# A change to a kernel

A Trainium2 kernel in raw Bass. Each change is traced through the code before it is run; then its result is given, and at the end why.

## The inputs

From the reference program:

~~~python
D_MODEL = 1024
BATCH = 1
SEQ = 256
DEPTH = 2
GRID_W = 64
CTX_LEN = 256
N_MOD = 6
RMS_EPS = 1e-6
ML_HEADS = 4
ML_DQK = D_MODEL // 8
ML_DV = D_MODEL // 4
ML_CHUNK = 128
SS_INNER = D_MODEL
SS_HEADDIM = 64
SS_HEADS = SS_INNER // SS_HEADDIM
SS_GROUPS = 2
SS_RPG = SS_HEADS // SS_GROUPS
SS_STATE = 128
SS_CHUNK = 64
SS_CONV_CH = SS_INNER + 2 * SS_GROUPS * SS_STATE
MIX_W = ML_HEADS * ML_DV + SS_INNER
AB_SIZES = (ML_HEADS * ML_DQK, ML_HEADS * ML_DQK, ML_HEADS * ML_DV, ML_HEADS * ML_DV, 4 * ML_HEADS,
            SS_INNER, SS_CONV_CH, 2 * SS_HEADS)
AB_COLS = sum(AB_SIZES)
RW_HEADSZ = 64
RW_HEADS = D_MODEL // RW_HEADSZ
RW_DECAY_LORA = 64
RW_ICLR_LORA = 64
RW_GATE_LORA = 160
RW_GN_EPS = 64e-5
N_EXPERTS = 16
EC_CAPACITY_FACTOR = 2
EXPERT_FF = 11 * D_MODEL // 8
kernel_name = 'hybrid_mlstm_ssd_rwkv7_ec_moe_dit'
~~~

The reference program's inputs, by name, type and shape:

~~~text
x: float32 [1, 256, 1024]
c: float32 [1, 1024]
ctx: float32 [1, 256, 1024]
c_ctx: float32 [1024]
ada_w: float32 [2, 1024, 6144]
ada_b: float32 [2, 6144]
norm_g: float32 [2, 4, 1024]
router_w: float32 [2, 1024, 16]
exp_w1: float32 [2, 16, 1024, 1408]
exp_w3: float32 [2, 16, 1024, 1408]
exp_w2: float32 [2, 16, 1408, 1024]
ab_w_in: float32 [1, 1024, 5680]
ab_w_out: float32 [1, 2048, 1024]
ml_gate_b: float32 [1, 2, 2, 4]
ml_norm_g: float32 [1, 1024]
ss_conv_w: float32 [1, 3, 3, 1536]
ss_conv_b: float32 [1, 1536]
ss_dt_bias: float32 [1, 2, 16]
ss_A_log: float32 [1, 2, 16]
ss_D: float32 [1, 16]
ss_norm_g: float32 [1, 1024]
rw_mu: float32 [1, 6, 1024]
rw_wr: float32 [1, 1024, 1024]
rw_wk: float32 [1, 1024, 1024]
rw_wv: float32 [1, 1024, 1024]
rw_wo: float32 [1, 1024, 1024]
rw_w0: float32 [1, 2, 1024]
rw_w1: float32 [1, 2, 1024, 64]
rw_w2: float32 [1, 2, 64, 1024]
rw_a0: float32 [1, 1024]
rw_a1: float32 [1, 1024, 64]
rw_a2: float32 [1, 64, 1024]
rw_g1: float32 [1, 1024, 160]
rw_g2: float32 [1, 160, 1024]
rw_kk: float32 [1, 1024]
rw_ka: float32 [1, 1024]
rw_rk: float32 [1, 16, 64]
rw_lnx_g: float32 [1, 1024]
rw_lnx_b: float32 [1, 1024]
~~~

## The kernel

This version passes the check below. Parts that the changes do not touch are left out, as marked.

~~~python
from contextlib import ExitStack
import concourse.bass as bass
from concourse import mybir
F32 = mybir.dt.float32
U32 = mybir.dt.uint32
ALU = mybir.AluOpType
ACT = mybir.ActivationFunctionType
AX = mybir.AxisListType
P = 128
D = 1024
DC = D // P
SEG = 256
T = 2 * SEG
# ... lines 14 to 19 left out
SS_H, SS_HD, SS_G, SS_N = 16, 64, 2, 128
SS_HG = SS_H // SS_G
CONV = 1536
CT = CONV // P
GRID = 64
NE, FF, CAP = 16, 1408, 32
# ... lines 26 to 35 left out
class Chain:
    def __init__(self, sem):
        self.sem, self.n, self.base = sem, 0, 0
    def do(self, ins):
        ins.then_inc(self.sem, 1)
        self.n += 1
    def join(self, eng):
        eng.wait_ge(self.sem, self.base + self.n)
    def step(self, eng, ins):
        self.do(ins)
        self.join(eng)
# ... lines 47 to 55 left out
def setup(nc, ctx, a):
# ... lines 57 to 61 left out
    def sem(name):
        g.names += 1
        g.passing.append(nc.alloc_semaphore(f"{name}_{g.names}"))
        return g.passing[-1]
    def place(scope, name, shape, dt=F32):
        g.names += 1
        return scope.enter_context(nc.sbuf_tensor(f"{name}_{g.names}", shape, dt))
    g.sem, g.place = sem, place
    g.dve, g.act, g.pool = Chain(sem("vector_done")), Chain(sem("scalar_done")), Chain(sem("gpsimd_done"))
    g.passing = []
    keep = lambda name, shape, dt=F32: ctx.enter_context(nc.sbuf_tensor(name, shape, dt))
    g.ident = keep("ident", [P, P])
    g.ones = keep("ones", [P, P])
    g.upper = keep("upper", [P, P])
    g.lower = keep("lower", [P, P])
# ... lines 77 to 82 stand in the diff
    g.modp = dram("mod_rows", [2, 2, ADA])
    g.rwk, g.rwv, g.rwr = dram("rwkv_k", [P, DC, T]), dram("rwkv_v", [P, DC, T]), dram("rwkv_r", [P, DC, SEG])
    return g
COL_MOD = (0, 96)
COL_P2, COL_P3, COL_P4 = 192, 304, 424
def mod_col(layer, stream, k, dc):
    return COL_MOD[layer] + stream * 48 + k * 8 + dc
def stage_constants_and_modulation(g):
    nc, a = g.nc, g.a
    HALF = ADA // 2
    RING = 4
    with ExitStack() as ctx:
        sb = lambda name, shape: g.place(ctx, name, shape)
        slab = sb("ada_slab", [P, RING, HALF])
# ... lines 97 to 101 left out
        bias = sb("mod_bias", [96, 2, P])
# ... lines 103 to 105 left out
        s_load, s_slab, s_used, s_mm = g.sem("rows_loaded"), [g.sem(f"slab{i}_loaded") for i in range(RING)], g.sem("slab_used"), g.sem("half_done")
        s_tr, s_trc, s_silu, s_const, s_evict = g.sem("transposed"), g.sem("tr_copied"), g.sem("silu_ready"), g.sem("consts_ready"), g.sem("half_evicted")
        s_raw, s_back, s_fin, s_set, s_rowout = [g.sem("raw_stored_even"), g.sem("raw_stored_odd")], g.sem("raw_back"), g.sem("mod_ready"), g.sem("fills_ready"), g.sem("mod_stored")
        s_one, s_x = g.sem("plus_placed"), g.sem("x_loaded")
        r2, r3, r4 = prow
        with nc.Block() as block:
            @block.sync
            def _(sp):
# ... lines 114 to 132 left out
                for layer in range(2):
                    for half in range(2):
                        for dc in range(DC):
                            if n >= RING:
                                sp.wait_ge(s_used, n - RING + 1)
                            sp.dma_start(slab[:, n % RING, :],
                                         a["ada_w"][layer, dc * P:(dc + 1) * P, half * HALF:(half + 1) * HALF]
                                         ).then_inc(s_slab[n % RING], 16)
                            n += 1
                sp.dma_start(g.x[:, 0:2, :], a["ctx"].rearrange("b (t p) d -> p (b t) d", p=P)).then_inc(s_x, 16)
                sp.dma_start(g.x[:, 2:4, :], a["x"].rearrange("b (t p) d -> p (b t) d", p=P)).then_inc(s_x, 16)
                sp.wait_ge(s_x, 32)
# ... lines 145 to 156 left out
            def _(pe):
# ... lines 158 to 165 left out
                for h in range(4):
                    if h >= 2:
                        pe.wait_ge(s_evict, h - 1)
                    for dc in range(DC):
                        pe.wait_ge(s_slab[n % RING], 16 * (n // RING + 1))
# ... lines 171 to 175 left out
                        mm.then_inc(s_used, 1)
# ... lines 177 to 181 left out
            def _(dve):
# ... lines 183 to 188 left out
                dve.tensor_copy(g.cols[:, COL_P2:COL_P2 + 112], g.ps[5][:, 0:112]).then_inc(s_trc, 1)
                dve.tensor_copy(g.cols[:, COL_P3:COL_P3 + 120], g.ps[6][:, 0:120]).then_inc(s_trc, 1)
                dve.tensor_copy(g.cols[:, COL_P4:COL_P4 + 80], g.ps[7][:, 0:80]).then_inc(s_trc, 1)
                for h in range(4):
                    dve.wait_ge(s_used, DC * (h + 1))
# ... lines 194 to 201 left out
                for layer in range(2):
# ... lines 203 to 210 left out
                    dve.tensor_copy(g.cols[:, COL_MOD[layer]:COL_MOD[layer] + 96], g.ps[4 + layer][:, 0:96]).then_inc(s_trc, 1)
            @block.scalar
            def _(act):
# ... lines 214 to 216 left out
                for layer in range(2):
                    for st in range(2):
                        act.dma_start(bias[48 * st:48 * st + 48, layer, :],
                                      a["ada_b"][layer].rearrange("(r p) -> r p", p=P)).then_inc(s_one, 16)
                        for k, norm in ((1, 0), (4, 2)):
                            act.dma_start(gains[48 * st + 8 * k:48 * st + 8 * k + 16, layer, :],
                                          a["norm_g"][layer, norm:norm + 2].rearrange("k (r p) -> (k r) p", p=P)).then_inc(s_one, 16)
# ... lines 224 to 226 left out
                for h in range(4):
# ... lines 228 to 233 left out
                    if half:
# ... lines 235 to 241 left out
                        act.dma_start(g.modp[layer].rearrange("s (r p) -> (s r) p", p=P), modr[:, :]).then_inc(s_rowout, 16)
                act.wait_ge(s_rowout, 32)
def stage_norm(g, layer, which, t0, ctx):
    nc = g.nc
    nt = NT - t0
    with ExitStack() as own:
        sq = g.place(own, "norm_sq", [P, D])
        s_ss, s_root, s_xn, s_tp, s_ev = (g.sem(n) for n in ("squares_summed", "root_ready", "xn_ready", "xn_transposed", "hT_evicted"))
        ssq = g.small[:, 0:4]
        root = g.small[:, 4:8]
        rstd = g.small[:, 8:12]
        with nc.Block() as block:
            @block.scalar
            def _(act):
# ... lines 256 to 260 left out
                act.activation(root[:, t0:NT], ssq[:, t0:NT], ACT.Sqrt, bias=g.eps[:, 0:1], scale=1.0 / D).then_inc(s_root, 1)
                n = 0
                for dc in range(DC):
                    act.wait_ge(s_tp, dc + 1)
                    for st, lo, hi in ((1, 0, 2 - t0), (0, 2 - t0, nt)):
# ... lines 266 to 268 left out
                        col = mod_col(layer, st, which * 3 + 1, dc)
                        sh = mod_col(layer, st, which * 3, dc)
                        act.activation(g.hT[:, dc, (t0 + lo) * P:(t0 + hi) * P], g.ps[dc % 4][:, lo * P:hi * P],
                                       ACT.Identity, bias=g.cols[:, sh:sh + 1], scale=g.cols[:, col:col + 1]).then_inc(s_ev, 1)
            @block.vector
            def _(dve):
                dve.wait_ge(s_root, 1)
                g.dve.step(dve, dve.reciprocal(rstd[:, t0:NT], root[:, t0:NT]))
                for t in range(t0, NT):
                    dve.tensor_scalar(g.xn[:, t, :], g.x[:, t, :], rstd[:, t:t + 1], None, ALU.mult).then_inc(s_xn, 1)
            @block.tensor
            def _(pe):
                pe.wait_ge(s_xn, nt)
                segs = 2 if t0 == 0 else 1
                for dc in range(DC):
                    if dc >= 4:
                        pe.wait_ge(s_ev, segs * (dc - 3))
                    for t in range(nt):
                        mm = pe.transpose(g.ps[dc % 4][:, t * P:(t + 1) * P], g.xn[:, t0 + t, dc * P:(dc + 1) * P], g.ident[:, :])
                    mm.then_inc(s_tp, 1)
def stage_project(g):
    nc, a = g.nc, g.a
    RING = 2
# ... lines 292 to 294 left out
    with ExitStack() as ctx:
        sb = lambda name, shape: g.place(ctx, name, shape)
# ... lines 297 to 299 left out
        s_w, s_small, s_spread = [g.sem(f"w_slab{i}") for i in range(RING)], g.sem("w_small"), g.sem("w_spread")
        s_mm, s_ev, s_slabfree, s_conv = g.sem("product_ready"), g.sem("product_out"), g.sem("slab_free"), g.sem("convolved")
        with nc.Block() as block:
            @block.sync
            def _(sp):
                for n, (_, c0, _, _) in enumerate(slabs):
                    if n >= RING:
                        sp.wait_ge(s_slabfree, n - RING + 1)
                    sp.dma_start(slab[:, n % RING, :, :], w[0, :, c0:c0 + 512].rearrange("(c p) n -> p c n", p=P)).then_inc(s_w[n % RING], 16)
                    if n == 1:
                        sp.wait_ge(s_spread, 1)
                        cols = lambda c0, m: w[0, :, c0:c0 + m].rearrange("(c p) n -> p c n", p=P)
                        for d in range(2):
                            for f in range(2):
                                sp.dma_start(wg[:, :, 64 * f + 32 * d:64 * f + 32 * d + 4], cols(COL_GATE + 8 * d + 4 * f, 4)).then_inc(s_small, 16)
                            sp.dma_start(wd[:, :, 32 * d:32 * d + 16], cols(COL_DT + 16 * d, 16)).then_inc(s_small, 16)
            @block.tensor
            def _(pe):
# ... lines 318 to 322 left out
                for n, (kind, _, _, _) in enumerate(slabs):
                    pe.wait_ge(s_w[n % RING], 16 * (n // RING + 1))
# ... lines 325 to 368 left out
            def _(dve):
# ... lines 370 to 382 left out
                for j in (0, 2):
                    lo, hi = max(0, 1 - j), min(SEG, SEG + 1 - j)
# ... lines 385 to 388 left out
                rows = SEG // GRID
                grid = lambda x, c: x[:, c, SEG:T].rearrange("p (r w) -> p r w", w=GRID)
                for i in range(3):
                    for j in range(3):
# ... lines 393 to 395 left out
                        lo, hi = max(0, 1 - j), min(GRID, GRID + 1 - j)
# ... lines 397 to 422 left out
def stage_mlstm(g):
    nc, a = g.nc, g.a
    ROW = lambda d, h: 32 * d + h
    FULL = [[[(1, 4)], [(2, 4)], [(3, 4)], []], [[(2, 4)], [(0, 1), (2, 4)], [], [(2, 3)]]]
    SEES = [[[0], [0, 1], [0, 1, 2], [0, 1, 2, 3]], [[0, 1], [1], [0, 1, 2, 3], [0, 1, 3]]]
    with ExitStack() as ctx:
        sb = lambda name, shape: g.place(ctx, name, shape)
        e = sb("ml_weights", [P, 2, NT, T])
        diag = sb("ml_diag", [P, 2, NT, P])
# ... lines 432 to 441 left out
        s_bias, s_zero, s_lin, s_ln, s_rows, s_cols, s_colsc = (g.sem(n) for n in ("gate_bias", "bias_zeroed", "forget_linear", "forget_log", "gate_rows", "gate_cols", "gate_cols_copied"))
        s_enm, s_score, s_bc, s_diag, s_exp, s_w, s_num, s_out = (g.sem(n) for n in ("enm", "scores", "m_spread", "diag_ready", "exp_ready", "weights_ready", "num_ready", "num_out"))
        s_sq, s_rt, s_sig, s_y, s_tp, s_ev = (g.sem(n) for n in ("ml_squares", "ml_root", "ml_sigmoid", "ml_y", "ml_transposed", "ml_evicted"))
        with nc.Block() as block:
# ... lines 446 to 538 left out
            def _(act):
# ... lines 540 to 546 left out
                for u in range(2 * ML_H):
# ... lines 548 to 551 left out
                    for st in range(NT):
                        g.act.do(act.activation(e[:, d, st, st * P:(st + 1) * P], diag[:, d, st, :], ACT.Exp))
                        for lo, hi in FULL[d][st]:
                            g.act.do(act.activation(e[:, d, st, lo * P:hi * P], g.ps[4 + d][:, lo * P:hi * P], ACT.Exp,
                                                    bias=gcol[:, st, ROW(d, h):ROW(d, h) + 1]))
# ... lines 557 to 568 left out
                for c in range(DC):
                    act.wait_ge(s_tp, c + 1)
                    act.activation(g.mixT[:, c, :], g.ps[c % 4][:, :], ACT.Copy, scale=g.cols[:, COL_P4 + c:COL_P4 + c + 1]).then_inc(s_ev, 1)
            @block.tensor
            def _(pe):
# ... lines 574 to 580 left out
                def spread(u):
# ... lines 582 to 585 left out
                    pe.matmul(g.ps[4 + d][:, :], g.ident[:, r:r + 1].broadcast_to([P, P]), negw[:, :], start=True, stop=True).then_inc(s_bc, 1)
                def scores(h):
                    if h:
                        pe.wait_ge(s_w, 2 * h)
# ... lines 590 to 593 left out
                def numerators(u):
                    h, d = u // 2, u % 2
                    pe.wait_ge(s_w, u + 1)
# ... lines 597 to 612 left out
                for c in range(DC):
# ... lines 614 to 618 left out
                    mm.then_inc(s_tp, 1)
def stage_ssd(g):
    nc, a = g.nc, g.a
    HW = SS_HG * SS_HD
    ROW = lambda d, h: 32 * d + h
    ORDER = ((0, 1, 2, 3), (1, 0, 3, 2))
    UNITS = [(d, h) for d in range(2) for h in range(SS_H)]
    with ExitStack() as ctx:
        sb = lambda name, shape: g.place(ctx, name, shape)
# ... lines 628 to 645 left out
        (s_par, s_z, s_abs, s_u, s_ln, s_wend, s_rows, s_col, s_colc, s_einc, s_ae) = (g.sem("ss_" + n) for n in (
            "params", "zeroed", "abs", "one_plus", "log", "wexp", "rows", "cols", "cols_out", "exps", "aend_spread"))
        (s_tp, s_tpv, s_tpa, s_g, s_gm, s_xd, s_yd, s_bc, s_df, s_ex, s_w, s_in, s_out) = (g.sem("ss_" + n) for n in (
            "x_transposed", "x_out_v", "x_out_a", "g_ready", "g_masked", "xdt", "y_init", "acum_spread", "diff", "exp", "weights", "intra", "intra_out"))
        (s_xp, s_loc, s_int, s_h, s_ya, s_silu, s_u2, s_sq, s_n, s_t2, s_e2) = (g.sem("ss_" + n) for n in (
            "xp", "local_state", "inter", "state", "inter_added", "silu", "gated", "squares", "normed", "y_transposed", "y_evicted"))
        with nc.Block() as block:
# ... lines 653 to 660 left out
            def _(dve):
# ... lines 662 to 702 left out
                for k in range(0, 10, 2):
                    dve.wait_ge(s_tp, k + 1)
# ... lines 705 to 716 left out
                def difference(u):
                    d, h = UNITS[u]
                    dve.wait_ge(s_bc, u + 1)
                    if u >= 2:
                        dve.wait_ge(s_w, u - 1)
# ... lines 722 to 739 left out
                spread = lambda x, c, d, gr: x[:, c, ROW(d, SS_HG * gr):ROW(d, SS_HG * gr) + SS_HG].rearrange("p (h o) -> p h o", o=1).broadcast_to([P, SS_HG, SS_HD])
# ... lines 741 to 769 left out
                dve.wait_ge(s_sq, 1)
# ... lines 771 to 776 left out
            def _(act):
# ... lines 778 to 780 left out
                act.activation(one[:, :], one[:, :], ACT.Exp, scale=-1.0).then_inc(s_u, 1)
# ... lines 782 to 784 left out
                for k in range(1, 10, 2):
                    act.wait_ge(s_tp, k + 1)
# ... lines 787 to 789 left out
                act.activation(wend[:, :], wend[:, :], ACT.Exp, scale=-1.0).then_inc(s_wend, 1)
# ... lines 791 to 807 left out
                act.activation(ssq[:, 1, :], ssq[:, 0, :], ACT.Sqrt, bias=g.eps[:, 0:1], scale=1.0 / HW).then_inc(s_sq, 1)
                for c in range(DC):
                    act.wait_ge(s_t2, c + 1)
                    act.activation(g.mixT[:, 8 + c, :], g.ps[c % 4][:, :], ACT.Copy, scale=g.cols[:, COL_P4 + 8 + c:COL_P4 + 9 + c]).then_inc(s_e2, 1)
            @block.gpsimd
            def _(pool):
# ... lines 814 to 822 left out
                for u, (d, h) in enumerate(UNITS):
# ... lines 824 to 826 left out
                    pool.tensor_tensor(w[:, u % 2, :, :], e[:, u % 2, :, :], gm[:, d, h // SS_HG, :, :], ALU.mult).then_inc(s_w, 1)
# ... lines 828 to 838 left out
            def _(pe):
# ... lines 840 to 843 left out
                for k in range(10):
# ... lines 845 to 853 left out
                    mm.then_inc(s_tp, 1)
                pe.wait_ge(s_rows, 1)
                cols = lambda bank, src: [pe.transpose(g.ps[bank][:, 48 * c:48 * c + 48], src[:, c * P:(c + 1) * P], g.ident[0:48, 0:48]) for c in range(NT)][-1]
                cols(5, ac).then_inc(s_col, 1)
                cols(6, g.dt).then_inc(s_col, 1)
                pe.matmul(g.ps[4][:, 0:192], g.ones[0:48, :], bd[:, :, :].rearrange("p c r -> p (c r)"), start=True, stop=True).then_inc(s_ae, 1)
                pe.wait_ge(s_wend, 1)
                cols(7, wend).then_inc(s_col, 1)
                def spread(u):
# ... lines 863 to 868 left out
                    pe.matmul(g.ps[u % 2][:, :], g.ident[:, r:r + 1].broadcast_to([P, P]), acw[:, :], start=True, stop=True).then_inc(s_bc, 1)
# ... lines 870 to 872 left out
                for u, (d, h) in enumerate(UNITS):
                    if u + 1 < len(UNITS):
                        spread(u + 1)
                    pe.wait_ge(s_w, u + 1)
# ... lines 877 to 907 left out
class Tail:
    def __init__(self, g, ctx, layer, which, t0, tmp=None, gain=None):
        self.g, self.layer, self.which, self.t0 = g, layer, which, t0
        sb = lambda name, shape: g.place(ctx, name, shape)
        self.gain = gain if gain is not None else sb("tail_gain", [P, 2, D])
        self.tmp = sb("tail_tmp", [P, 2, 512]) if tmp is None else tmp
        self.ssq = sb("tail_ssq", [P, 4, 8])
        (self.s_gain, self.s_ready, self.s_sq, self.s_sum, self.s_root, self.s_tmp, self.s_add) = (g.sem("tail_" + n) for n in (
            "gain_loaded", "product_ready", "squared", "summed", "root", "scaled", "added"))
    def load(self, eng):
        for st in range(2):
            if st == 1 and self.t0:
                continue
            eng.dma_start(self.gain[:, st, :], self.g.modp[self.layer, st:st + 1, self.which * D:(self.which + 1) * D].broadcast_to([P, D])).then_inc(self.s_gain, 16)
    def scalar(self, act):
        g, t0 = self.g, self.t0
        for t in range(t0, NT):
            act.wait_ge(self.s_ready, t - t0 + 1)
            for h in range(2):
                if t > t0 or h:
                    g.act.join(act)
                g.act.do(act.activation(self.tmp[:, 0, :], g.ps[2 * (t - t0) + h][:, :], ACT.Square, accum_out=self.ssq[:, 0, 2 * t + h:2 * t + h + 1]))
        g.act.join(act)
        act.activation(self.ssq[:, 1, 0:1], self.ssq[:, 0, 2 * t0:2 * t0 + 1], ACT.Copy).then_inc(self.s_sq, 1)
        act.wait_ge(self.s_sum, 1)
        act.activation(self.ssq[:, 2, t0:NT], self.ssq[:, 1, t0:NT], ACT.Sqrt, bias=g.eps[:, 0:1], scale=1.0 / D).then_inc(self.s_root, 1)
    def vector(self, dve):
        g, t0 = self.g, self.t0
        dve.wait_ge(self.s_sq, 1)
        halves = self.ssq[:, 0, :].rearrange("p (t h) -> p t h", h=2)
        dve.tensor_tensor(self.ssq[:, 1, t0:NT], halves[:, t0:NT, 0], halves[:, t0:NT, 1], ALU.add).then_inc(self.s_sum, 1)
        dve.wait_ge(self.s_root, 1)
# ... lines 940 to 952 left out
            for h in range(2):
                x = self.g.x[:, t, 512 * h:512 * h + 512]
                pool.wait_ge(self.s_tmp, n + 1)
                pool.tensor_tensor(x, self.tmp[:, n % 2, :], x, ALU.add).then_inc(self.s_add, 1)
                n += 1
def stage_out(g, layer, w, kc, src, t0):
    nc = g.nc
    RING = 4
# ... lines 961 to 967 stand in the diff
                for k in range(kc):
                    if k >= RING:
# ... lines 970 to 975 stand in the diff
                    pe.wait_ge(s_w[k % RING], 16 * (k // RING + 1))
                    for t in range(t0, NT):
                        for h in range(2):
                            mm = pe.matmul(g.ps[2 * (t - t0) + h][:, :], src[:, k, t * P:(t + 1) * P], slab[:, k % RING, 512 * h:512 * h + 512],
                                           start=(k == 0), stop=(k == kc - 1))
                        if k == kc - 1 and t < NT - 1:
                            mm.then_inc(tail.s_ready, 1)
                    mm.then_inc(tail.s_ready if k == kc - 1 else s_used, 1)
# ... lines 984 to 992 left out
def stage_moe(g, layer, t0, out=None):
    nc, a = g.nc, g.a
    segs = (1,) if t0 else (0, 1)
    ns, nt = len(segs), NT - t0
    M = CAP * ns
    NB = NE // 4
    SL = [(0, 512), (512, 1024), (1024, FF)]
    PAIR_SLOT, PAIR_VISIT, VISITS = (0, 1, 2, 0), (1, 1, 1, 2), (2, 1, 1)
    GROUP_SLOT, GROUP_VISIT, GVISITS, GROUP = (0, 1, 0), (1, 1, 2), (2, 1), ((0, 4), (4, 8), (8, FC))
    w1, w3, w2 = (a[n][layer] for n in ("exp_w1", "exp_w3", "exp_w2"))
    with ExitStack() as ctx:
        sb = lambda name, shape, dt=F32: g.place(ctx, name, shape, dt)
        wa = sb("moe_w13", [P, 3, 2, 2, FF])
        wb = sb("moe_w2", [P, 2, 4, D])
        xn = sb("moe_xn", [P, NT, D])
# ... lines 1008 to 1024 stand in the diff
        own = sb("own_expert", [48, NE])
        tok = sb("token_number", [P, 2])
        norm = sb("moe_norm", [P, 3, NT])
        tssq = sb("moe_tail_norm", [P, 3, NT])
# ... lines 1029 to 1035 stand in the diff
        acc = xn
        def pair_in(sp, e, c):
            for k, w in enumerate((w1, w3)):
                sp.dma_start(wa[:, PAIR_SLOT[c], k, :, :].rearrange("p r f -> p (r f)"),
                             w[e].rearrange("(p c) f -> p (c f)", c=DC)[:, 2 * c * FF:2 * (c + 1) * FF]).then_inc(s_wa[PAIR_SLOT[c]], 16)
        def group_in(sp, e, c):
            lo, hi = GROUP[c]
# ... lines 1043 to 1062 stand in the diff
                g.pool.do(pool.memset(own[:, :], 0.0))
                g.pool.do(pool.iota(tok[:, :], [[P, 2]], base=0, channel_multiplier=1, allow_small_or_imprecise_dtypes=True))
                g.pool.join(pool)
                g.pool.step(pool, pool.affine_select(out=own[:, :], in_=own[:, :], compare_op=ALU.not_equal, fill=1.0, base=0, pattern=[[-1, NE]], channel_multiplier=1))
                pool.affine_select(out=own[:, :], in_=own[:, :], compare_op=ALU.not_equal, fill=1.0, base=-32, pattern=[[-1, NE]], channel_multiplier=1).then_inc(s_own, 1)
            @block.scalar
            def _(act):
                def root(n):
                    act.wait_ge(s_sq, n + 1)
                    act.activation(norm[:, 1, t0 + n:t0 + n + 1], norm[:, 0, t0 + n:t0 + n + 1], ACT.Sqrt, bias=g.eps[:, 0:1], scale=1.0 / D).then_inc(s_root, 1)
                for n in range(nt):
                    act.activation(sq[:, t0 + n, :], g.x[:, t0 + n, :], ACT.Square, accum_out=norm[:, 0, t0 + n:t0 + n + 1]).then_inc(s_sq, 1)
                    if n:
                        root(n - 1)
                root(nt - 1)
                for n in range(nt):
# ... lines 1079 to 1087 stand in the diff
            def _(pe):
                def turn(n):
                    pe.wait_ge(s_xn, n + 1)
                    if n >= 2:
                        pe.wait_ge(s_eva, 4 * (n - 1))
                        pe.wait_ge(s_evd, 4 * (n - 1))
                    for h in range(2):
                        for i in range(4):
                            mm = pe.transpose(g.ps[2 * (n % 2) + h][:, i * P:(i + 1) * P], xn[:, t0 + n, (4 * h + i) * P:(4 * h + i + 1) * P], g.ident[:, :])
                        mm.then_inc(s_tp, 1)
                def logits(n):
                    t = t0 + n
                    pe.wait_ge(s_eva, 4 * (n + 1))
                    pe.wait_ge(s_evd, 4 * (n + 1))
                    for dc in range(DC):
                        mm = pe.matmul(g.ps[4][32 * t:32 * t + 32, 0:P], rw[:, dc, :], hT[:, dc, t * P:(t + 1) * P], start=(dc == 0), stop=(dc == DC - 1))
                    mm.then_inc(s_lg, 1)
                turn(0)
                pe.wait_ge(s_rw, 16)
                for n in range(nt):
                    if n + 1 < nt:
                        turn(n + 1)
                    logits(n)
                pe.wait_ge(s_lgc, 1)
                pe.transpose(g.ps[5][:, 0:P], lgt[:, :], g.ident[:, :]).then_inc(s_lgt, 1)
                pe.wait_ge(s_aff, 1)
                for j in range(2):
                    mm = pe.transpose(g.ps[6][0:48, j * P:(j + 1) * P], aff[:, j, :], g.ident[:, :])
                mm.then_inc(s_at, 1)
                pe.wait_ge(s_bd, 1)
                for n, s in enumerate(segs):
                    pe.matmul(g.ps[n][:, :], g.ones[32 * s:32 * s + 16, :], bdx[32 * s:32 * s + 16, :, :].rearrange("r e c -> r (e c)"), start=True, stop=True).then_inc(s_bc, 1)
            @block.vector
# ... lines 1121 to 1146 stand in the diff
                wide = lambda x: x.rearrange("p (t o) -> p t o", o=1).broadcast_to([P, nt, NE])
                dv.step(dve, dve.tensor_reduce(st8[:, 0, t0:NT], psl, AX.X, ALU.max))
                dve.tensor_tensor(lg[:, t0:NT, :], psl, wide(st8[:, 0, t0:NT]), ALU.subtract).then_inc(s_max, 1)
                dve.wait_ge(s_e, 1)
                dv.step(dve, dve.tensor_reduce(st8[:, 1, t0:NT], lg[:, t0:NT, :], AX.X, ALU.add))
                dv.step(dve, dve.reciprocal(st8[:, 2, t0:NT], st8[:, 1, t0:NT]))
                for s in segs:
                    dv.do(dve.tensor_tensor(aff[:, :, 32 * s:32 * s + NE], lg[:, 2 * s:2 * s + 2, :],
                                            st8[:, 2, 2 * s:2 * s + 2].rearrange("p (t o) -> p t o", o=1).broadcast_to([P, 2, NE]), ALU.mult))
                dv.join(dve)
                dve.memset(g.small[:, 0:1], 0.0).then_inc(s_aff, 1)
                dve.wait_ge(s_at, 1)
                dv.step(dve, dve.tensor_copy(atr[:, :], g.ps[6][0:48, 0:SEG]))
                for k in range(CAP // 8):
                    dv.step(dve, dve.max(mx[:, :], atr[:, :]))
                    dv.step(dve, dve.max_index(ix[:, 8 * k:8 * k + 8], mx[:, :], atr[:, :]))
                    if k < CAP // 8 - 1:
                        dv.step(dve, dve.match_replace(atr[:, :], mx[:, :], atr[:, :], -1.0))
                dv.step(dve, dve.tensor_copy(ixf[:, :], ix[:, :]))
# ... lines 1166 to 1172 stand in the diff
                        dv.do(dve.tensor_scalar(sel[:, s, j, :], g.ps[n][:, :], tok[:, j:j + 1], None, ALU.is_equal))
                dv.join(dve)
        PUT = [(s, j) for s in segs for j in range(2)]
        TILES = [(t, h) for t in range(t0, NT) for h in range(2)]
        EARLY = [TILES[n * nt // 2:(n + 1) * nt // 2] for n in range(4)]
        first_of = [sum(len(x) for x in EARLY[:j]) for j in range(4)]
        (s_ua, s_ub, s_s, s_hid, s_ht, s_hto, s_o, s_gt, s_x, s_ws, s_st, s_sto, s_cm, s_cmo, s_fin, s_acc, s_tsq, s_troot, s_tg, s_tgain, s_add, s_store) = (g.sem("moe_" + n) for n in (
            "w13_used", "w2_used", "silu_ready", "hid_ready", "hidT_ready", "hidT_out", "rows_out", "picked", "xT_ready", "put_rows", "put_turned", "put_out", "early_sum", "early_kept",
            "last_sum", "sum_ready", "tail_squares", "tail_root", "tail_scaled", "tail_gain", "added", "stored"))
        with nc.Block() as block:
            @block.sync
            def _(sp):
# ... lines 1185 to 1196 left out
                for e in range(NE):
# ... lines 1198 to 1204 left out
                    if e + 1 < NE:
                        pair(e + 1, 0)
                    group(e, 2)
                sp.wait_ge(s_ua, 4 * (NE - 1) + 2)
                for st in range(2):
                    if st == 1 and t0:
                        continue
                    sp.dma_start(gain[:, st, :], g.modp[layer, st:st + 1, 5 * D:6 * D].broadcast_to([P, D])).then_inc(s_tgain, 16)
                if out is not None:
                    for n in range(nt):
# ... lines 1215 to 1233 stand in the diff
                        pe.wait_ge(s_cmo, first_of[j] + n)
                    for b in range(NB - 1):
                        mm = pe.matmul(g.ps[7][:, :], selt[:, t // 2, b, (t % 2) * P:(t % 2 + 1) * P], oe[:, t // 2, b, 512 * h:512 * h + 512], start=(b == 0), stop=(b == NB - 2))
                    mm.then_inc(s_cm, 1)
                for q in range(4):
                    pick(0, q)
                for e in range(NE):
# ... lines 1241 to 1247 stand in the diff
                        for r in range(2):
# ... lines 1249 to 1263 stand in the diff
                    if e:
                        pe.wait_ge(s_hto, 2 * e)
                    for c in range(FC):
                        mm = pe.transpose(g.ps[3 + c // 8][:, (c % 8) * M:(c % 8 + 1) * M], hid[:, c::FC], g.ident[0:M, 0:M])
                        if c in (7, FC - 1):
                            mm.then_inc(s_ht, 1)
                    if e:
                        pe.wait_ge(s_o, e)
                    for gr, (lo, hi) in enumerate(GROUP):
                        sl = GROUP_SLOT[gr]
                        pe.wait_ge(s_wb[sl], 16 * (GVISITS[sl] * e + GROUP_VISIT[gr]))
                        if gr != 1:
                            pe.wait_ge(s_hto, 2 * e + 1 + gr // 2)
                        for c in range(lo, hi):
                            for m in range(2):
                                mm = pe.matmul(g.ps[5 + m][64 * m:64 * m + M, :], hidt[:, c, :], wb[:, sl, c - lo, 512 * m:512 * m + 512], start=(c == 0), stop=(c == FC - 1))
# ... lines 1280 to 1287 stand in the diff
                    if i == NB - 1 and len(EARLY[j]) > 1:
                        early(j, 1)
                pe.wait_ge(s_o, NE)
                pe.wait_ge(s_cmo, len(TILES))
                for n, t in enumerate(range(t0, NT)):
                    for h in range(2):
                        mm = pe.matmul(g.ps[2 * n + h][:, :], selt[:, t // 2, NB - 1, (t % 2) * P:(t % 2 + 1) * P], oe[:, t // 2, NB - 1, 512 * h:512 * h + 512], start=True, stop=True)
                    mm.then_inc(s_fin, 1)
            @block.scalar
            def _(act):
                def keep(j, n):
                    t, h = EARLY[j][n]
                    act.wait_ge(s_cm, first_of[j] + n + 1)
                    act.activation(acc[:, t, 512 * h:512 * h + 512], g.ps[7][:, :], ACT.Copy).then_inc(s_cmo, 1)
                for e in range(NE):
# ... lines 1303 to 1306 left out
                    for k, (lo, hi) in enumerate(SL):
                        act.activation(hid[:, lo:hi], g.ps[k][0:M, 0:hi - lo], ACT.Silu).then_inc(s_s, 1)
                    if i == NB - 1:
                        keep(j, 0)
                    if e:
                        act.wait_ge(s_ub, 3 * e)
                    for k, (lo, hi) in enumerate(((0, 8), (8, FC))):
                        act.wait_ge(s_ht, 2 * e + 1 + k)
                        act.activation(hidt[:, lo:hi, :], g.ps[3 + k][:, 0:(hi - lo) * M].rearrange("p (c m) -> p c m", m=M), ACT.Copy).then_inc(s_hto, 1)
                    if i == 0 and j < len(PUT):
                        s, k = PUT[j]
                        act.wait_ge(s_st, j + 1)
                        act.activation(selt[:, s, :, k * P:(k + 1) * P], g.ps[7][:, :].rearrange("p (b t) -> p b t", b=NB), ACT.Copy).then_inc(s_sto, 1)
                    if i == NB - 1 and len(EARLY[j]) > 1:
                        keep(j, 1)
                for n, t in enumerate(range(t0, NT)):
                    act.wait_ge(s_acc, 2 * n + 2)
                    act.activation(tsq[:, t, :], acc[:, t, :], ACT.Square, accum_out=tssq[:, 0, t:t + 1]).then_inc(s_tsq, 1)
                    act.wait_ge(s_tsq, n + 1)
                    act.activation(tssq[:, 1, t:t + 1], tssq[:, 0, t:t + 1], ACT.Sqrt, bias=g.eps[:, 0:1], scale=1.0 / D).then_inc(s_troot, 1)
            @block.vector
            def _(dve):
                def rows_in(i, q):
                    dve.wait_ge(s_gt, 4 * i + q + 1)
# ... lines 1331 to 1337 stand in the diff
                for e in range(NE):
                    i, j = e // 4, e % 4
                    for k, (lo, hi) in enumerate(SL):
# ... lines 1341 to 1349 stand in the diff
                            dve.wait_ge(s_st, j)
                        dve.tensor_tensor(wsel[:, :].rearrange("p (e c) -> p e c", e=NE), sel[:, s, k, :].rearrange("p (e c) -> p e c", e=NE),
                                          aff[:, k, 32 * s:32 * s + NE].rearrange("p (e o) -> p e o", o=1).broadcast_to([P, NE, CAP]), ALU.mult).then_inc(s_ws, 1)
                    dve.wait_ge(s_ub, 3 * (e + 1))
                    for n, s in enumerate(segs):
                        for m in range(2):
                            ins = dve.tensor_copy(oe[32 * j:32 * j + 32, s, i, 512 * m:512 * m + 512], g.ps[5 + m][64 * m + 32 * n:64 * m + 32 * n + 32, :])
                    ins.then_inc(s_o, 1)
# ... lines 1358 to 1381 left out
def stage_rwkv_project(g):
    nc, a = g.nc, g.a
    RING = 2
    MU = COL_P2
    order = ((1, "w"), (4, "a"), (5, "g"), (2, "k"), (3, "v"), (0, "r"))
    lo_of = {"g": SEG, "r": SEG}
    W = {"k": a["rw_wk"], "v": a["rw_wv"], "r": a["rw_wr"]}
    with ExitStack() as ctx:
        sb = lambda name, shape: g.place(ctx, name, shape)
        xx = sb("shift", [P, DC, T])
        mix = sb("mixture", [P, 2, DC, T])
        slab = sb("rw_slab", [P, RING, DC, 256])
        lora = sb("rw_lora", [P, DC, 128 + 64 + 160])
        s_lora, s_slab, s_free, s_mix, s_used, s_mm, s_ev = g.sem("lora_loaded"), [g.sem(f"rw_slab{i}") for i in range(RING)], g.sem("rw_slab_free"), g.sem("mixed"), g.sem("mix_used"), g.sem("rw_product"), g.sem("rw_out")
        s_kept = g.sem("rw_kept")
        with nc.Block() as block:
            @block.sync
            def _(sp):
# ... lines 1400 to 1404 left out
                for name in "kvr":
                    for q in range(4):
                        if n >= RING:
                            sp.wait_ge(s_free, n - RING + 1)
                        sp.dma_start(slab[:, n % RING, :, :], W[name][0, :, 256 * q:256 * q + 256].rearrange("(c p) n -> p c n", p=P)).then_inc(s_slab[n % RING], 16)
# ... lines 1410 to 1415 left out
            def _(dve):
                for s in range(2):
                    lo, hi = SEG * s, SEG * (s + 1)
# ... lines 1419 to 1425 left out
                for n, (m, name) in enumerate(order):
                    lo = lo_of.get(name, 0)
                    if n >= 2:
                        dve.wait_ge(s_used, n - 1)
# ... lines 1430 to 1433 left out
            def _(pe):
                k = 0
                pe.wait_ge(s_lora, 64)
                for n, (m, name) in enumerate(order):
# ... lines 1438 to 1440 left out
                    for q, part in enumerate(parts):
                        if k >= 8:
                            pe.wait_ge(s_ev, k - 7)
                        if part is None:
                            ns = 4 * (n - 3) + q // 2
                            if q % 2 == 0:
                                pe.wait_ge(s_slab[ns % RING], 16 * (ns // RING + 1))
                        rows = part[1] - part[0] if part else P
# ... lines 1449 to 1456 left out
                    pe.nop().then_inc(s_used, 1)
            @block.scalar
            def _(act):
# ... lines 1460 to 1464 left out
                act.activation(g.tg[:, 0, :], g.ps[2][:, 0:SEG], ACT.Sigmoid).then_inc(s_ev, 1)
                act.wait_ge(s_mm, 4)
                act.activation(g.tg[0:32, 1, :], g.ps[3][0:32, 0:SEG], ACT.Sigmoid).then_inc(s_ev, 1)
                for k in range(4, 28):
# ... lines 1469 to 1471 left out
                    act.activation(dst[:, q, :], g.ps[k % 8][:, 0:SEG] if dst is g.rT else g.ps[k % 8][:, :], ACT.Copy).then_inc(s_ev, 1)
def stage_rwkv_masks(g):
    nc = g.nc
    s_a, s_b = g.sem("mask_filled"), g.sem("mask_cut")
# ... lines 1476 to 1507 left out
def stage_rwkv(g):
# ... lines 1509 to 1514 left out
    with ExitStack() as ctx:
        sb = lambda name, shape: g.place(ctx, name, shape)
# ... lines 1517 to 1544 left out
        S = {n: g.sem("rw_" + n) for n in names}
# ... lines 1546 to 1554 left out
        with nc.Block() as block:
# ... lines 1556 to 1564 left out
            def _(sp):
                def pair(i):
                    one_ = (lambda x: x[:, i, :]) if isinstance(i, int) else (lambda x: x[:, bass.ds(i, 1), :].rearrange("p o t -> p (o t)"))
                    cols = slice(0, P) if isinstance(i, int) else bass.ds(i * P, P)
# ... lines 1569 to 1726 left out
            def _(act):
                def squares(i):
                    W(act, "cum", i, 3, 1)
                    act.activation(t2[:, :], kk[:, :], ACT.Square).then_inc(S["kksq"], 1)
                def decays(i, d):
                    W(act, "lora_mm", i, 4, d + 1)
                    act.activation(sg[d][:, :], g.ps[6 + d][:, :], ACT.Sigmoid, bias=par[:, d:d + 1]).then_inc(S["sig"], 1)
                def rates(i):
                    W(act, "lora_mm", i, 4, 3)
                    act.activation(al[:, :], g.ps[2][:, :], ACT.Sigmoid, bias=par[:, 2:3]).then_inc(S["iclr"], 1)
                def gates(i):
                    W(act, "lora_mm", i, 4, 4)
                    act.activation(gp[:, :], g.ps[6][:, 0:SEG], ACT.Copy).then_inc(S["gate"], 1)
# ... lines 1740 to 1808 left out
            def _(pe):
# ... lines 1810 to 1837 left out
                def core(i, nxt):
# ... lines 1839 to 1932 left out
                    def own(k):
# ... lines 1934 to 2000 left out
def layer0(g):
    nc = g.nc
    with ExitStack() as ctx:
        sb = lambda name, shape: g.place(ctx, name, shape)
# ... lines 2005 to 2009 left out
        with ExitStack() as ml:
# ... lines 2011 to 2018 left out
            with nc.sbuf_tensor("conv_in", [P, CT, T], F32) as g.xbc:
# ... lines 2020 to 2028 left out
        sb = lambda name, shape: g.place(ctx, name, shape)
# ... lines 2030 to 2079 left out
~~~

## The check

Each version is built for the chip and then run in the instruction-level simulator with its race detector on. The run must end, and the outputs must be finite and agree with the reference within bounds. A version can fail by a data race, a semaphore race, a deadlock, NaN or inf, wrong values, a read of memory that it has not written, or a refusal by the build. The simulator fills memory that was never written with NaN and refuses most reads of bytes that still belong to an earlier tile.

## Change 1, to the kernel above

~~~diff
--- before.py
+++ after.py
@@ -77,6 +77,7 @@
     g.cols = keep("cols", [P, 512])
     g.x = keep("x_res", [P, NT, D])
     g.small = keep("small", [P, 64])
+    g.modc = keep("moe_mod_cols", [P, 2, 2, DC])
     g.ps = [ctx.enter_context(nc.psum_tensor(f"bank{i}", [P, 512], F32)) for i in range(8)]
     dram = lambda name, shape: nc.dram_tensor(name, shape, F32).ap()
     g.modraw = dram("mod_raw", [2, 2, ADA])
@@ -961,7 +962,7 @@
     with ExitStack() as ctx:
         slab = g.place(ctx, "wo_slab", [P, RING, D])
         tail = Tail(g, ctx, layer, 2, t0)
-        s_w, s_used = [g.sem(f"wo_slab{i}") for i in range(RING)], g.sem("wo_used")
+        s_w, s_used, s_modc = [g.sem(f"wo_slab{i}") for i in range(RING)], g.sem("wo_used"), g.sem("moe_mod_cols")
         with nc.Block() as block:
             @block.sync
             def _(sp):
@@ -970,6 +971,10 @@
                         sp.wait_ge(s_used, k - RING + 1)
                     sp.dma_start(slab[:, k % RING, :], w[k * P:(k + 1) * P, :]).then_inc(s_w[k % RING], 16)
                 tail.load(sp)
+                for s in range(2):
+                    for k in range(2):
+                        sp.dma_start(g.modc[:, s, k, :], g.modp[layer, 1 - s:2 - s, (3 + k) * D:(4 + k) * D].rearrange("o (p c) -> p (o c)", c=DC)).then_inc(s_modc, 16)
+                sp.wait_ge(s_modc, 64)
             @block.tensor
             def _(pe):
                 for k in range(kc):
@@ -1008,17 +1013,12 @@
         oe = sb("moe_rows", [P, 2, NB, D])
         selt = sb("moe_put", [P, 2, NB, SEG])
         sel = sb("moe_pick", [P, 2, 2, NE * CAP])
-        wsel = sb("moe_put_rows", [P, NE * CAP])
-        xg = sb("moe_xT", [P, 4, DC, M])
+        xg = sb("moe_xT", [P, 2, 4, DC, M])
         hid = sb("moe_silu", [M, FF])
         hidt = sb("moe_hidT", [P, FC, M])
         aff = sb("affinity", [P, 2, 48])
-        modc = sb("moe_mod_cols", [P, 2, 2, DC])
-        rw = sb("router_w", [P, DC, 32])
-        lgt = sb("logits_T", [P, P])
-        lg = sb("router_tmp", [P, 4, NE])
+        modc = g.modc
         st8 = sb("router_stat", [P, 4, 4])
-        atr = sb("affinity_rows", [48, SEG])
         mx = sb("top_values", [48, 8])
         ix = sb("top_index", [48, CAP], U32)
         ixf = sb("top_index_f", [48, CAP])
@@ -1029,7 +1029,13 @@
         flat = oe[:, :, :, :].rearrange("p s b d -> p (s b d)")
         hT = flat[:, 0:DC * T].rearrange("p (c t) -> p c t", c=DC)
         sq = flat[:, DC * T:DC * T + NT * D].rearrange("p (t d) -> p t d", t=NT)
-        bdx = flat[0:48, DC * T:DC * T + NE * CAP].rearrange("r (e c) -> r e c", e=NE)
+        spare = flat[:, DC * T:2 * DC * T]
+        bdx = spare[0:48, 0:NE * CAP].rearrange("r (e c) -> r e c", e=NE)
+        lgt = spare[:, 512:512 + P]
+        lg = spare[:, 640:640 + 4 * NE].rearrange("p (t e) -> p t e", t=4)
+        atr = spare[0:48, 768:768 + SEG]
+        wsel = oe[:, 0, NB - 1, 0:NE * CAP]
+        rw = xg[:, 1, :, :, :].rearrange("p a b c -> p (a b c)")[:, 0:DC * 32].rearrange("p (c e) -> p c e", c=DC)
         slot = lambda s: wa[:, s, :, :, :].rearrange("p k r f -> p (k r f)")
         gain = slot(1)[:, 0:2 * D].rearrange("p (s d) -> p s d", s=2)
         tsq = slot(2)[:, 0:NT * D].rearrange("p (t d) -> p t d", t=NT)
@@ -1043,20 +1049,17 @@
             sp.dma_start(wb[:, GROUP_SLOT[c], 0:hi - lo, :].rearrange("p r n -> p (r n)"),
                          w2[e].rearrange("(p c) n -> p (c n)", c=FC)[:, lo * D:hi * D]).then_inc(s_wb[GROUP_SLOT[c]], 16)
         s_wa, s_wb = [g.sem(f"moe_w13_{i}") for i in range(3)], [g.sem(f"moe_w2_{i}") for i in range(2)]
-        (s_rw, s_rwz, s_modc, s_sq, s_root, s_xn, s_tp, s_eva, s_evd, s_lg, s_lgc, s_lgt, s_max, s_e, s_aff, s_at, s_bd, s_bc, s_own) = (g.sem("route_" + n) for n in (
-            "weights", "weights_zeroed", "mod_cols", "squares", "root", "xn", "transposed", "out_scalar", "out_vector", "logits", "logits_kept", "logits_turned", "max", "exp", "affinity", "rows", "diag", "spread", "own"))
+        (s_rw, s_rwz, s_sq, s_root, s_xn, s_tp, s_eva, s_evd, s_lg, s_lgc, s_lgt, s_max, s_e, s_aff, s_at, s_bd, s_bc, s_own) = (g.sem("route_" + n) for n in (
+            "weights", "weights_zeroed", "squares", "root", "xn", "transposed", "out_scalar", "out_vector", "logits", "logits_kept", "logits_turned", "max", "exp", "affinity", "rows", "diag", "spread", "own"))
         with nc.Block() as block:
             @block.sync
             def _(sp):
                 sp.wait_ge(s_rwz, 1)
-                sp.dma_start(rw[:, :, 0:NE], a["router_w"][layer].rearrange("(c p) e -> p c e", p=P)).then_inc(s_rw, 16)
+                sp.dma_start(rw[:, :, 0:NE], a["router_w"][layer].rearrange("(p c) e -> p c e", c=DC)).then_inc(s_rw, 16)
                 for c in range(3):
                     pair_in(sp, 0, c)
                 for c in range(2):
                     group_in(sp, 0, c)
-                for s in segs:
-                    for k in range(2):
-                        sp.dma_start(modc[:, s, k, :], g.modp[layer, 1 - s:2 - s, (3 + k) * D:(4 + k) * D].rearrange("o (p c) -> p (o c)", c=DC)).then_inc(s_modc, 16)
             @block.gpsimd
             def _(pool):
                 pool.memset(rw[:, :, :], 0.0).then_inc(s_rwz, 1)
@@ -1079,9 +1082,8 @@
                     t = t0 + n
                     act.wait_ge(s_tp, 2 * n + 1)
                     for dc in range(4):
-                        col, sh = (mod_col(layer, 0 if t >= 2 else 1, 3 + k, dc) for k in (1, 0))
                         act.activation(hT[:, dc, t * P:(t + 1) * P], g.ps[2 * (n % 2)][:, dc * P:(dc + 1) * P],
-                                       ACT.Identity, bias=g.cols[:, sh:sh + 1], scale=g.cols[:, col:col + 1]).then_inc(s_eva, 1)
+                                       ACT.Identity, bias=modc[:, t // 2, 0, dc:dc + 1], scale=modc[:, t // 2, 1, dc:dc + 1]).then_inc(s_eva, 1)
                 act.wait_ge(s_max, 1)
                 act.activation(lg[:, t0:NT, :], lg[:, t0:NT, :], ACT.Exp).then_inc(s_e, 1)
             @block.tensor
@@ -1121,26 +1123,25 @@
             def _(dve):
                 dv = g.dve
                 dv.do(dve.memset(aff[:, :, :], 0.0))
-                dv.do(dve.memset(lgt[:, :], 0.0))
                 def scaled(n):
                     t = t0 + n
                     dve.wait_ge(s_root, n + 1)
                     dv.step(dve, dve.reciprocal(norm[:, 2, t:t + 1], norm[:, 1, t:t + 1]))
-                    dve.tensor_scalar(xn[:, t, :], g.x[:, t, :], norm[:, 2, t:t + 1], None, ALU.mult).then_inc(s_xn, 1)
+                    dve.tensor_scalar(xn[:, t, :].rearrange("p (c q) -> p q c", c=DC), g.x[:, t, :].rearrange("p (q c) -> p q c", c=DC),
+                                      norm[:, 2, t:t + 1], None, ALU.mult).then_inc(s_xn, 1)
                 def out_half(n):
                     t = t0 + n
                     dve.wait_ge(s_tp, 2 * n + 2)
                     for dc in range(4, DC):
-                        col, sh = (mod_col(layer, 0 if t >= 2 else 1, 3 + k, dc) for k in (1, 0))
                         dve.tensor_scalar(hT[:, dc, t * P:(t + 1) * P], g.ps[2 * (n % 2) + 1][:, (dc - 4) * P:(dc - 3) * P],
-                                          g.cols[:, col:col + 1], g.cols[:, sh:sh + 1], ALU.mult, ALU.add).then_inc(s_evd, 1)
+                                          modc[:, t // 2, 1, dc:dc + 1], modc[:, t // 2, 0, dc:dc + 1], ALU.mult, ALU.add).then_inc(s_evd, 1)
                 scaled(0)
                 for n in range(nt):
                     if n + 1 < nt:
                         scaled(n + 1)
                     out_half(n)
+                dv.step(dve, dve.memset(lgt[:, :], 0.0))
                 dve.wait_ge(s_lg, nt)
-                dv.join(dve)
                 dve.tensor_copy(lgt[32 * t0:P, :], g.ps[4][32 * t0:P, 0:P]).then_inc(s_lgc, 1)
                 dve.wait_ge(s_lgt, 1)
                 psl = g.ps[5][:, 0:P].rearrange("p (t e) -> p t e", e=32)[:, t0:NT, 0:NE]
@@ -1166,7 +1167,6 @@
                 dve.wait_ge(s_own, 1)
                 dve.tensor_tensor(bdx[:, :, :], own[:, :].rearrange("r (e o) -> r e o", o=1).broadcast_to([48, NE, CAP]),
                                   ixf[:, :].rearrange("r (o c) -> r o c", o=1).broadcast_to([48, NE, CAP]), ALU.mult).then_inc(s_bd, 1)
-                dve.wait_ge(s_modc, 32 * ns)
                 for n, s in enumerate(segs):
                     dve.wait_ge(s_bc, n + 1)
                     for j in range(2):
@@ -1215,19 +1215,23 @@
                         sp.wait_ge(s_add, n + 1)
                         sp.dma_start(out[0, n * P:(n + 1) * P, :], g.x[:, t0 + n, :]).then_inc(s_store, 16)
                     sp.wait_ge(s_store, 16 * nt)
-            PICK_BANK = (7, 0, 1, 2)
+            FIRST_BANK = (7, 0, 1, 2)
+            picked = lambda i, q: 2 * ns * (4 * i + q)
             @block.tensor
             def _(pe):
                 def pick(i, q):
+                    if i:
+                        pe.wait_ge(s_x, picked(i, q))
                     for k in range(2):
                         c = 2 * q + k
                         for n, s in enumerate(segs):
                             for j in range(2):
-                                mm = pe.matmul(g.ps[PICK_BANK[q]][:, (k * ns + n) * P:(k * ns + n + 1) * P], xn[:, 2 * s + j, c::DC],
+                                mm = pe.matmul(g.ps[7 if i else FIRST_BANK[q]][:, (k * ns + n) * P:(k * ns + n + 1) * P], xn[:, 2 * s + j, c * P:(c + 1) * P],
                                                sel[:, s, j, i * P:(i + 1) * P], start=(j == 0), stop=(j == 1))
                     mm.then_inc(s_gt, 1)
                 def early(j, n):
                     t, h = EARLY[j][n]
+                    pe.wait_ge(s_x, picked(NB, 0))
                     pe.wait_ge(s_o, 4 * (NB - 1))
                     pe.wait_ge(s_sto, len(PUT))
                     if first_of[j] + n:
@@ -1241,7 +1245,7 @@
                     i, j = e // 4, e % 4
                     if e:
                         pe.wait_ge(s_hid, e)
-                    pe.wait_ge(s_x, 8 * ns * (i + 1))
+                    pe.wait_ge(s_x, picked(i + 1, 0))
                     for pr in range(4):
                         sl = PAIR_SLOT[pr]
                         pe.wait_ge(s_wa[sl], 32 * (VISITS[sl] * e + PAIR_VISIT[pr]))
@@ -1249,15 +1253,12 @@
                             c = 2 * pr + r
                             for k, (lo, hi) in enumerate(SL):
                                 for m in range(2):
-                                    mm = pe.matmul(g.ps[k][64 * m:64 * m + M, 0:hi - lo], xg[:, j, c, :], wa[:, sl, m, r, lo:hi], start=(c == 0), stop=(c == DC - 1))
+                                    mm = pe.matmul(g.ps[k][64 * m:64 * m + M, 0:hi - lo], xg[:, i % 2, j, c, :], wa[:, sl, m, r, lo:hi], start=(c == 0), stop=(c == DC - 1))
                         mm.then_inc(s_ua, 1)
-                    if j == 3 and i < NB - 1:
-                        if i == 0:
-                            pe.wait_ge(s_sto, min(3, len(PUT)))
-                        pick(i + 1, 0)
-                        pe.wait_ge(s_hid, e + 1)
-                        for q in range(1, 4):
-                            pick(i + 1, q)
+                    if i < NB - 1:
+                        if i == 0 and j:
+                            pe.wait_ge(s_sto, min(j, len(PUT)))
+                        pick(i + 1, j)
                     if i == NB - 1:
                         early(j, 0)
                     pe.wait_ge(s_hid, e + 1)
@@ -1280,8 +1281,7 @@
                         mm.then_inc(s_ub, 1)
                     if i == 0 and j < len(PUT):
                         pe.wait_ge(s_ws, j + 1)
-                        if j:
-                            pe.wait_ge(s_sto, j)
+                        pe.wait_ge(s_x, picked(1, j + 1))
                         for b in range(NB):
                             mm = pe.transpose(g.ps[7][:, b * P:(b + 1) * P], wsel[:, b * P:(b + 1) * P], g.ident[:, :])
                         mm.then_inc(s_st, 1)
@@ -1331,7 +1331,7 @@
                     for k in range(2):
                         for n, s in enumerate(segs):
                             c = 2 * q + k
-                            dve.tensor_scalar(xg[:, :, c, CAP * n:CAP * (n + 1)], g.ps[PICK_BANK[q]][:, (k * ns + n) * P:(k * ns + n + 1) * P].rearrange("p (e c) -> p e c", e=4),
+                            dve.tensor_scalar(xg[:, i % 2, :, c, CAP * n:CAP * (n + 1)], g.ps[7 if i else FIRST_BANK[q]][:, (k * ns + n) * P:(k * ns + n + 1) * P].rearrange("p (e c) -> p e c", e=4),
                                               modc[:, s, 1, c:c + 1], modc[:, s, 0, c:c + 1], ALU.mult, ALU.add).then_inc(s_x, 1)
                 for q in range(4):
                     rows_in(0, q)
@@ -1341,9 +1341,8 @@
                         dve.wait_ge(s_s, 3 * e + k + 1)
                         ins = dve.tensor_tensor(hid[:, lo:hi], g.ps[k][64:64 + M, 0:hi - lo], hid[:, lo:hi], ALU.mult)
                     ins.then_inc(s_hid, 1)
-                    if j == 3 and i < NB - 1:
-                        for q in range(4):
-                            rows_in(i + 1, q)
+                    if i < NB - 1:
+                        rows_in(i + 1, j)
                     if i == 0 and j < len(PUT):
                         s, k = PUT[j]
                         if j:
~~~

### Trace

1. The diff, hunk by hunk.
 - `g.modc` [128,2,2,8] becomes a permanent tensor.
 - `stage_out` gains `s_modc`, four DMAs from `g.modp` and `wait_ge(s_modc, 64)`.
 - `xg` gains a leading dimension of 2. `wsel`, `rw`, `lgt`, `lg` and `atr` become views, and `modc` becomes the alias.
 - `router_w` loads as `(p c) e`. The modc DMAs leave block one.
 - `hT` eviction on both engines reads `modc`, and `xn` is stored permuted.
 - The `lgt` memset moves later, and `wait_ge(s_modc, 32*ns)` goes.
 - `pick` uses bank 7 for i > 0, with waits on `s_x`. One pick is issued per expert, with a matching `rows_in`.
 - The put transposes wait on `s_x` instead of `s_sto`.

2. Space. Bytes per partition in `stage_moe`:
 - wa 67584, wb 32768, xn 16384, oe 32768, selt 8192, sel 8192, xg 2·4·8·64·4 = 16384, hid 5632, hidt 2816 and aff 384 sum to 191104.
 - st8 64, mx 32, ix 128, ixf 128, own 64, tok 8, norm 48 and tssq 48 add 520, giving 191624.
 - Permanent tensors placed in `setup`: four of 512, cols 2048, x 16384, small 256 and modc 128, which is 20864.
 - The total is 212488 against 208 KiB = 212992, the usable size the Trainium skill's SBUF page gives as approximate. The margin is a few hundred bytes. Rounding the 8- and 48-byte tiles to 32 bytes adds 56. It fits on the printed tensors, narrowly; the callers' scopes are not printed.

3. Is the feature order consistent? `xn[:, t, c*128+q]` now receives `x[:, t, 8q+c]`. Transposing block c puts feature 8p+c on partition p. `router_w` as `(p c) e` and `modc` as `(p c)` give the same feature, and so does `w[e]` as `(p c) f`. `pick` changes from `c::DC` to `c*P:(c+1)*P`, so it selects the same features as before. For t = 0, `t // 2` = 0 loads `modp[layer, 1]`, the stream that `mod_col(..., 1, ...)` named. k = 1 is the scale and k = 0 the shift. The values agree.

4. Who writes `g.modc`? `stage_out` does: 4 DMAs × 16 = 64, waited for in full on sync before the block ends. Its readers are in a later stage. The layer calls are left out, but `stage_out` takes `layer` as `stage_moe` does. Both pointer scalars are fp32 [P,1], so the operands are legal.

5. Do the `spare` views collide? `spare` is columns 4096:8192 of `flat`, over `sq`. Its parts are bdx 0:512, lgt 512:640, lg 640:704 and atr 768:1024, which are disjoint. Could `memset(lgt)` meet a late Square write? By then the vector queue has passed `wait_ge(s_root, nt)`. Each root waited `s_sq`, the completion of the matching Square. `dv.step` also joins the aff memset, covering the deleted `dv.join`. That closes.

6. `rw` lies in `xg[:, 1]`, 256 of at least 1024 columns. It is read by the logits in block one and overwritten by `rows_in(1, .)` in block two, with a block end between. `wsel` lies in `oe[:, 0, 3, 0:512]`. It is written at e = 0..3, while `oe` index i = 3 is first written at e = 12, after `wait_ge(s_ub, 39)`, which follows the transposes in PE order. `hT` there is dead by block two. No overlap in time.

7. Bank 7 between picks. With ns = 2, `picked(i,q)` = 4(4i+q). At e = 0, `pick(1,0)` waits s_x ≥ 16, meaning all of group 0 is evicted. The vector engine's `rows_in(1,0)` waits s_gt ≥ 5 and raises s_x to 20. At e = 1, `pick(1,1)` waits 20. Deadlock? `pick` precedes PE's `wait_ge(s_hid, e + 1)`, and the vector engine runs its hid multiplies before `rows_in`. Those need only the main matmuls and Silu. No cycle.

8. `xg` halves: `rows_in(2, .)` at e = 4..7 overwrites half 0, last read by e = 3's main matmuls. The pick behind s_gt comes later in PE order, and the Trainium skill says matmuls complete in program order. `acc` shares `xn`, and the scalar write follows s_cm, after `wait_ge(s_x, picked(NB,0))` and every pick. Both are ordered.

9. Bank 7 between the put transposes and the picks. Layer 0 with t0 = 0 has len(PUT) = 4. At e = 0 the transpose fills bank 7, s_st becomes 1, and scalar copies it to `selt`, raising s_sto to 1. At e = 1, `wait_ge(s_sto, min(j, len(PUT)))` waits 1 before `pick(1,1)`. Likewise e = 2 waits 2 and e = 3 waits 3.

10. What guards the fourth put? At the end of e = 3 PE transposes put 3 into bank 7, making s_st 4. Scalar then reads all of `g.ps[7]` and raises s_sto to 4. At e = 4, i = 1, so `if i == 0 and j` is false. PE's waits up to `pick(2,0)` are:
 - s_hid ≥ 4, raised by the vector engine in e = 3 before put 3;
 - s_x ≥ 32, completed by `rows_in(1,3)`, also before put 3;
 - the s_wa loads, whose slots are freed by PE's own s_ua;
 - `pick`'s own `wait_ge(s_x, picked(2, 0))`, 32 again.

 None follows scalar's copy.

11. Does another path carry it? The first scalar-derived wait in e = 4 is s_hid ≥ 5, through Silu of e = 4, and it stands after `pick(2,0)`. The old code made its next pick after put 3 only at e = 7, past s_hto and s_hid waits that scalar reaches after the copy. So the PE write of bank 7 and the scalar read of `g.ps[7]` are unordered. The skill's PSUM page makes a TensorE write against a ScalarE read of one bank and quadrant a collision, and even without one the put matrix could be overwritten. The main matmuls of e = 4 make it unlikely in time but do not order it.

12. With t0 = 2, len(PUT) = 2 and e = 2 waits s_sto ≥ 2, so that call is covered. Forecast: the unordered access on bank 7 at e = 4 of the t0 = 0 call stands on every schedule and should be reported as a data race. The narrow margin is the lesser risk.

Verdict before the run: it fails with a data race (chance of passing: 10 in 100).

### Result

The version failed with a data race.

~~~text
PsumBankConflict: PSUM bank conflict (core 0): PE WRITE(bank7) and the earlier Activation READ(bank7) both use PSUM bank 7, partitions 0-31, and nothing orders them: the earlier instruction is Activation instruction #334 and engine PE is only synchronized with Activation instructions through #333.
Prior Instruction I-6048 : ACT Activation wait:S[moe_put_turned_226]>=4 out=[dt.float32@moe_put_179_set+1152:[[2048, 128], [256, 4], [1, 128]]] in=[dt.float32@bank7_set:[[512, 128], [1, 512]], 0, 1, 0] func=ActivationFunctionType.Copy  update:S[moe_put_out_227]++1
Current Instruction I-4779 :  PE Matmult wait:S[moe_xT_ready_224]>=32 out=[dt.float32@bank7_set:[[512, 128], [1, 128]]] in=[dt.float32@moe_pick_180_set+256:[[2048, 128], [1, 128]], dt.float32@moe_xn_177_set:[[4096, 128], [1, 128]]] start_tensor_calc=True stop_tensor_calc=False tile_size=(128, 128) tile_position=(0, 0) 
~~~

## Trying a fix

Steps 10 and 11 already found this fault. Activation #334 is scalar's copy of put 3 after `moe_put_turned` ≥ 4; the PE Matmult waiting `moe_xT_ready` ≥ 32 is `pick(2, 0)` at e = 4. The guard `if i == 0 and j` drops the wait for `s_sto` ≥ 4 there.

~~~diff
--- before.py
+++ after.py
@@ -1257,6 +1257,6 @@
                         mm.then_inc(s_ua, 1)
                     if i < NB - 1:
-                        if i == 0 and j:
-                            pe.wait_ge(s_sto, min(j, len(PUT)))
+                        if e:
+                            pe.wait_ge(s_sto, min(e, len(PUT)))
                         pick(i + 1, j)
                     if i == NB - 1:
~~~

At e = 4 the wait becomes 4, so `pick(2, 0)` follows scalar's last put copy; e = 1 to 3 keep their counts. That copy needs only put 3's transposes, issued earlier by PE, so no cycle forms. With t0 = 2 the count stays capped at 2. No space is added. What remains is a fault hidden later: the half-buffer picks, the early sums, or the second layer's call, none of which shows an open order in the printed lines. Chance of passing: 88 in 100.

The patched version passed the check.

The patch cures the race in the t0 = 0 call: at e = 4 `pick(2, 0)` now waits for scalar's copy of put 3. The t0 = 2 call was already covered at e = 2. It was not run on a chip. It gives up only an unsafe overlap. From e = 5 to 11 the wait repeats a count already met and adds no order.

## Why change 1 failed

The rule is the PSUM skill page's: accesses by two engines to one bank and quadrant must be ordered. In the passing kernel the next pick after put 3 came at e = 7, past the `s_hid` wait for 5, a count that needs Silus which scalar issues after the copy. On a chip an overlap raises `PSUM_COLLISION` and gives wrong data; the 48 main matmuls issued first make it less likely but do not order it (not run).

The trace in hindsight. The verdict was right, and steps 10 and 11 decided it.

Step 11 is false in "The first scalar-derived wait in e = 4 is s_hid ≥ 5". The `s_hid` wait for 4 comes earlier and also rests on scalar's Silus, those of e = 3. The true fact is that 5 is the first such count that covers put 3's copy.

The result settles step 2's doubt: the sums recount to 212488 and a margin of a few hundred bytes, left-out scopes aside, and both the failing version and the patched version were built. Step 4's reliance on left-out layer calls is not contradicted, since the patched version passed.

To carry over. When a loop's work on a shared PSUM bank is moved to earlier trips, check the trip just after a guarded range ends: the last reader on another engine must still be ordered before the bank's next matmul, by a wait on that reader or by one that implies it.
